# Two-layer trunk: gated scan, windowed attention and top-k routed experts

A Trainium2 kernel in Tile, and a series of changes to it. Each change is traced through the code, then its result is given.

The kernel runs two layers over a prompt group of 1024 tokens and a sample group of 256 tokens: norm, projections, gated scan (`hgrn`), attention, output projection, then sixteen experts. The projections use float32r high and low parts, so each of their 128-deep steps is three matmuls accumulated in PSUM, which ScalarE and VectorE evacuate. The code is written as generators that `lanes` interleaves against a modelled clock, always taking the first ready one, and this interleaving fixes the order in which tiles of a tag are first written. Tile inserts the semaphores and gives slots to tiles. Counters such as `normed`, `g`, `levels` and `tails` hold one generator's code behind another's.

## The inputs

The reference program's inputs, by name, type and shape:

~~~text
x_prompt: float32 [1, 1024, 1024]
x_sample: float32 [1, 256, 1024]
norm1_w: float32 [2, 1024]
w_in: float32 [2, 1024, 4352]
lb_fwd_logits: float32 [2, 640]
lb_bwd_logits: float32 [2, 640]
hgrn_norm_w: float32 [2, 640]
w_out: float32 [2, 1024, 1024]
norm2_w: float32 [2, 1024]
w_router: float32 [2, 1024, 16]
w_gate: float32 [2, 16, 1024, 1024]
w_up: float32 [2, 16, 1024, 1024]
w_down: float32 [2, 16, 1024, 1024]
final_norm_w: float32 [1024]
~~~

## The kernel

This version passes the check below. Parts that the changes do not touch are left out, as marked.

~~~python
from contextlib import ExitStack, nullcontext
import numpy as np
import concourse.bass as bass
import concourse.tile as tile
from concourse import mybir
from concourse.masks import make_identity
F32 = mybir.dt.float32
F32R = mybir.dt.float32r
I32 = mybir.dt.int32
U32 = mybir.dt.uint32
AF = mybir.ActivationFunctionType
OP = mybir.AluOpType
AX = mybir.AxisListType
PSUM = bass.MemoryType.PSUM
DRAM = bass.MemoryType.DRAM
P = 128
D = 1024
DEPTH = 2
HH, HK = 5, 128
HW = 640
AW = 384
NEXP = 16
EPS = 1e-6
NEG = -1.0e30
MAGIC = 0x5F3759DF
# ... lines 26 to 49 left out
def ap_of(a, extra, dims):
    return bass.AP(tensor=a.tensor, offset=a.offset + extra, ap=[list(a.ap[0])] + [list(d) for d in dims])
class Group:
    def __init__(self, name, nt, unit, cap):
        self.name, self.nt, self.unit, self.cap = name, nt, unit, cap
        self.T = nt // P
        self.NC = nt // P
        self.split = min(self.T, 4)
def trunk_kernel(tc, I, O, dbg=None):
    nc = tc.nc
    st = ExitStack()
    dbg = dbg or {}
    with st:
        Body(tc, nc, I, O, dbg).run()
class Lane:
    def __init__(self, gen, ready):
        self.gen, self.ready = gen, ready
# ... lines 67 to 69 left out
    def __init__(self, body, real, per_elem, least):
        self.body, self.real, self.per_elem, self.least = body, real, per_elem, least
        self.free = 0.0
# ... lines 73 to 87 left out
    def __init__(self, body, nc):
        self.real = nc
        self.vector = Engine(body, nc.vector, 1.04, 70.0)
        self.scalar = Engine(body, nc.scalar, 0.9, 60.0)
    def __getattr__(self, name):
        return getattr(self.real, name)
class Body:
    def __init__(self, tc, nc, I, O, dbg):
        self.tc, self.I, self.O, self.dbg = tc, I, O, dbg
        self.nc = Issuer(self, nc)
        self.clock = self.dep = self.end = 0.0
        self.splits_of = {}
    def lanes(self, tasks, n=None):
        tasks = list(tasks)
        n = n or len(tasks)
        active = []
        while active or tasks:
            while len(active) < n and tasks:
                active.append(Lane(tasks.pop(0)(), self.clock))
            ready = [a for a in active if a.ready <= self.clock]
            if not ready:
                yield Wait(min(a.ready for a in active) - self.clock)
                continue
            lane = ready[0]
            self.dep = self.end = self.clock
            try:
                d = next(lane.gen)
            except StopIteration:
                active.remove(lane)
                continue
            if isinstance(d, Wait):
                lane.ready = self.clock + d
            elif d:
                lane.ready = max(self.end, self.clock) + d
            yield 0.0
    def after_all(self):
        self.dep = max(self.dep, self.end)
    def run_all(self, *gens):
        for d in self.lanes([lambda g=g: g for g in gens]):
            self.clock += d
    def run_until(self, state, keys, *gens):
        for d in self.lanes([lambda g=g: g for g in gens]):
            self.clock += d
            if all(state[k] for k in keys):
                break
    @staticmethod
    def seq(*gens):
        for g in gens:
            yield from g
# ... lines 137 to 148 left out
    def tr(self, out, src):
        k = src.shape[0]
        ins = self.nc.tensor.transpose(out, src, self.ident[:k, :k])
        self.clock += 112.0
        self.dep = self.end = self.clock + 100.0
        return ins
    def rsqrt(self, ss, n, scale, pool):
        nc = self.nc
        v = pool.tile([P, 4], F32, name="rsv")[:, :n]
        y = pool.tile([P, 4], F32, name="rsy")[:, :n]
        t = pool.tile([P, 4], F32, name="rst")[:, :n]
        xh = pool.tile([P, 4], F32, name="rsx")[:, :n]
# ... lines 161 to 171 left out
    def rms(self, outs, xs, w_row, pool, junk=None, spare=False):
        nc = self.nc
        n = len(xs)
        ss = pool.tile([P, 4], F32, name="nss")[:, :n]
# ... lines 176 to 187 left out
    def transpose_split(self, src, H, L, tp, name="tp"):
        nc = self.nc
        for q in range(2):
            t = tp.tile([P, 4, P], F32, name=name)
            for j in range(4):
                c = (4 * q + j) * P
                self.tr(t[:, j], src[:, c:c + P])
            self.split_from(t, H[:, 4 * q:4 * q + 4], L[:, 4 * q:4 * q + 4])
    def split_from(self, src, H, L):
        nc = self.nc
        self.hsplit = nc.scalar.activation(H, src, AF.Copy)
        self.after_all()
        self.lsplit = nc.vector.tensor_tensor(L, src, H.bitcast(F32), OP.subtract)
    def wblk(self, seg, pools, kc=4, after=None, queues=None):
        return self.wparts(self.wload(seg, pools, kc, queues), pools, after)
    def wload(self, seg, pools, kc=4, queues=None):
        rp, nr = pools[:2]
        raws = []
        for k0 in range(0, 8, kc):
            raw = rp.tile([P, kc, seg.shape[-1]], F32, name="raw", bufs=nr)
            q = queues[k0 // kc] if queues else self.nc.sync
            q.dma_start(raw, seg[P * k0:P * (k0 + kc), :].rearrange("(k p) f -> p k f", p=P))
            raws.append(raw)
        return raws
    def wparts(self, raws, pools, after=None):
        nc = self.nc
        wp, nh = pools[2:]
        out = []
        for i, raw in enumerate(raws):
            H = wp.tile(list(raw.shape), F32R, name="wH", bufs=nh)
            L = wp.tile(list(raw.shape), F32R, name="wL", bufs=nh)
            a, b = after[min(i, len(after) - 1)] if after else (None, None)
            with self.behind(a):
                h = nc.scalar.activation(H, raw, AF.Copy).ins
            with self.behind(b):
                self.splits = [h, nc.vector.tensor_tensor(L, raw, H.bitcast(F32), OP.subtract).ins]
            out.append((raw, H, L))
            self.splits_of[id(out[-1])] = self.splits
        return out
    def behind(self, ins):
        return self.tc.issue_after(ins.ins) if ins is not None else nullcontext()
    def mm3(self, out, lhs, rhs):
        nc = self.nc
        for k in range(8):
            self.mm(out, lhs(k, 0), rhs(k, 0), start=k == 0, stop=False)
            self.mm(out, lhs(k, 0), rhs(k, 1), start=False, stop=False)
            self.mm(out, lhs(k, 1), rhs(k, 0), start=False, stop=k == 7)
    def mm3y(self, out, lhs, rhs, order=range(8), stop=True):
        for i, k in enumerate(order):
            self.mm(out, lhs(k, 0), rhs(k, 0), start=i == 0, stop=False)
            self.mm(out, lhs(k, 0), rhs(k, 1), start=False, stop=False)
            self.mm(out, lhs(k, 1), rhs(k, 0), start=False, stop=stop and i == 7)
            if i % 2 and i < 7:
                yield 0.0
    @staticmethod
    def wop(blk, c0, n):
        kc = 8 // len(blk)
        return lambda k, s: blk[k // kc][1 + s][:, k % kc, c0:c0 + n]
    @staticmethod
    def top(hT, t0, n):
        return lambda k, s: hT[s][:, k, t0:t0 + n]
    @staticmethod
    def rows_of(src, n):
        return bass.AP(tensor=src.tensor, offset=src.offset, ap=[[0, P], [1, n]])
    def row_bcast(self, pool, src, n, name, bufs=1, queue=None):
        t = pool.tile([P, n], F32, name=name, bufs=bufs)
        (queue or self.nc.sync).dma_start(t, self.rows_of(src, n))
        return t
    def run(self):
        tc, nc, I, O = self.tc, self.nc, self.I, self.O
        with ExitStack() as ctx:
            self.cp = ctx.enter_context(tc.tile_pool(name="const", bufs=1))
            dr = ctx.enter_context(tc.tile_pool(name="scratch", bufs=1, space=DRAM))
            self.sm = ctx.enter_context(tc.tile_pool(name="small", bufs=3))
            for nm in ("mm", "tp", "lv", "sc"):
                setattr(self, nm + "p", ctx.enter_context(tc.tile_pool(name=nm, bufs=2, space=PSUM)))
            self.ident = self.cp.tile([P, P], F32, name="ident")
            make_identity(nc.real, self.ident)
            gp, gs = Group("p", 1024, 512, 128), Group("s", 256, 256, 32)
            self.groups = (gp, gs)
            for g, nm in ((gp, "x_prompt"), (gs, "x_sample")):
                g.xin = I[nm].rearrange("b s d -> (b s) d")
                g.xb = dr.tile([g.nt, D], F32, name="xb" + g.name)
                g.xn = dr.tile([g.nt, D], F32, name="xn" + g.name)
                g.vg = dr.tile([g.nt, 2 * HW], F32, name="vg" + g.name)
                g.qkv = dr.tile([g.nt, 3, 3, P], F32, name="qkv" + g.name)
                g.ob = dr.tile([3, g.nt, 132], F32, name="ob" + g.name)
                g.mb = [[dr.tile([g.unit, n], F32, name=f"mb{g.name}{u}{k}") for k, n in enumerate((4 * P, P))]
                        for u in range(g.nt // g.unit)]
                g.out = O["y_" + nm[2:]].rearrange("b s d -> (b s) d")
            self.next_rows()
            self.load_next(gs.xin, (nc.sync, nc.scalar))
            for l in range(DEPTH):
                with ExitStack() as rt:
                    self.rp = rt.enter_context(self.pool("route"))
                    self.mixers(l)
                    self.moe(l)
            self.nx.close()
    def next_rows(self):
        self.nx = ExitStack()
        self.nxt = self.nx.enter_context(self.pool("next", "right")).tile([P, 2, D], F32, name="nx")
    def load_next(self, src, queues):
        for i in range(2):
            queues[i].dma_start(self.nxt[:, i], src[P * i:P * i + P, :])
    def norm_next(self, w, junk):
        for i in range(2):
            x = self.nxt[:, i]
            self.rms([x], [x], w, self.sm, junk)
    def pool(self, name, side="left"):
        return self.tc.tile_pool(name=name, bufs=1, reuse_waits="tile", side=side)
    def constants(self):
        nc, I, cp = self.nc, self.I, self.cp
        self.cmask = cp.tile([P, 168], U32, name="cmask")
        nc.sync.dma_start(self.cmask, I["c_cmask"])
        self.quad = cp.tile([P, 5 + NEXP], F32, name="quad")
        nc.sync.dma_start(self.quad, I["c_quad"])
        self.lb, self.oml = {}, {}
        for d, nm in (("f", "lb_fwd_logits"), ("b", "lb_bwd_logits")):
            t = cp.tile([P, 2, HH], F32, name="lbt")
            nc.sync.dma_start(t, I[nm].rearrange("l (h k) -> k l h", k=HK))
            m = cp.tile([P, HH], F32, name="lbm")
# ... lines 309 to 312 left out
            s = cp.tile([P, HH], F32, name="lbs")
            nc.vector.tensor_tensor(s, t[:, 0], t[:, 1], OP.add)
            nc.vector.reciprocal(s, s)
            lb = cp.tile([P, HH], F32, name="lb" + d)
            om = cp.tile([P, HH], F32, name="om" + d)
# ... lines 318 to 320 left out
    def mixers(self, l):
        gp, gs = self.groups
        nc, tc = self.nc, self.tc
        pool = self.pool
        with ExitStack() as left, ExitStack() as right:
            proj, projs, blk = ExitStack(), ExitStack(), ExitStack()
            hTp = self.new_hT(gp, proj.enter_context(pool("hTp")))
            hTs = self.new_hT(gs, projs.enter_context(pool("hTs")))
            rw, wa, sp = (blk.enter_context(pool(n)) for n in ("rawA", "wA", "stage"))
            state = dict(normed=0, all_normed=0, v=0, g=0, s=0, best=0, started=0, turned=0, multiplied=0, ended=0,
                         projected=0, attended=0, scanned=0, loaded=0, p=0, merged=0)
            wp = (rw, 2, wa, 4)
            with pool("norm1", "right") as xp:
                w1 = xp.tile([P, D], F32, name="w1")
                nc.sync.dma_start(w1, self.rows_of(self.I["norm1_w"][l], D))
                junk = xp.tile([P, D], F32, name="junk")
# ... lines 337 to 347 left out
                projecting = self.project(l, hTs, hTp, sp, wp, first, state, 2)
                self.run_until(state, ("all_normed",), projecting, self.norm_in(l, gp, hTp, xp, w1, junk, state))
                if l == 0:
                    self.constants()
            self.nx.close()
            wb = right.enter_context(pool("wB", "right"))
            self.wb, self.heads = wb, {}
            self.head_raw = rw, "raw", 2
            gs.next, gp.next = gp, None
            gp.ps, gp.ps_name, gs.ps, gs.ps_name = self.mmp, "mm", self.lvp, "lv"
            for j in range(3):
                self.load_head(l, gs, 0, j)
            def sample_hgrn():
                with pool("hgrns", "right") as hg:
                    yield from self.hgrn(l, gs, hTs, hg, ready=state)
            self.run_all(sample_hgrn(), projecting)
            blk.close()
            projs.close()
            weights = []
            scan = dict(levels=0, first=0, tails=0)
            attn = ExitStack()
            orw = right.enter_context(pool("orw", "right"))
            def after_projections():
                proj.close()
                op = left.enter_context(pool("wout"))
                weights.append(tuple(op.tile([P, 8, D], F32R, name=n) for n in ("oH", "oL")))
                state["projected"] = 1
            def prompt_hgrn(pool):
                yield from self.hgrn(l, gp, hTp, pool, after_projections, scan)
                state["scanned"] = 1
            def attention():
                yield from self.attention((gp, gs), attn.enter_context(pool("attn", "right")), 3, scan)
                attn.close()
                state["attended"] = 1
            def load_weights():
                yield from self.out_weights(l, orw, weights, state)
                state["loaded"] = 1
            def sample_rest(pools, consts):
                yield from self.until(state, "p", 8)
                yield from self.out_proj(l, gs, pools, weights[0], consts, state)
            with pool("hgrn", "right") as hg:
                self.head_raw = hg, "wr", 1
                loading = load_weights()
                gens = [attention(), prompt_hgrn(hg), loading]
                self.run_until(state, ("scanned", "attended"), *gens)
            with pool("turned", "right") as tu, pool("normed", "right") as no, pool("mixed", "right") as mi, \
                    pool("tail", "right") as wo:
                consts = self.tail_consts(l, wo)
                pools = tu, no, mi, wo
                self.run_all(loading, self.out_proj(l, gp, pools, weights[0], consts, state),
                             self.topk_merged(l, gp, no, state), sample_rest(pools, consts))
    def new_hT(self, g, pool):
        return tuple(pool.tile([P, 8, g.nt], F32R, name=n) for n in ("hTh", "hTl"))
    def norm_in(self, l, g, hT, xp, w1, junk, state):
        src = g.xin if l == 0 else g.xb
        i0 = 0
        for n in (2, 2, 4):
            xs = []
            for i in range(i0, i0 + n):
                x = xp.tile([P, D], F32, name="x", bufs=7)
                self.nc.sync.dma_start(x, src[P * i:P * (i + 1), :])
                xs.append(x)
            yield 2500.0
            self.rms(xs, xs, w1, self.sm, junk)
            yield 150.0
            for x in xs:
                c = slice(P * i0, P * (i0 + 1))
                self.transpose_split(x, hT[0][:, :, c], hT[1][:, :, c], self.tpp)
                i0 += 1
                state["normed"] = i0
                state["all_normed"] = int(i0 == g.T)
                yield 0.0
    def blocks(self, l):
        w_in = self.I["w_in"][l]
        v = [("v", b, w_in[:, 3 * HW + 320 * b:3 * HW + 320 * b + 320]) for b in range(4)]
        return v + [("qkv", j, w_in[:, 5 * HW + AW * j:5 * HW + AW * j + AW]) for j in range(3)]
    def project(self, l, hTs, hTp, pool, wp, first, state, ahead):
        gp, gs = self.groups
        blocks = self.blocks(l)
        nw = self.row_bcast(pool, self.I["hgrn_norm_w"][l], HW, "nw")
        parts = {0: first}
        order = [(b, gs) for b in range(ahead)] + [(b, gp) for b in range(ahead)]
        order += [(b, g) for b in range(ahead, len(blocks)) for g in (gs, gp)]
        def get(b):
            if b < len(blocks) and b not in parts:
                parts[b] = self.wblk(blocks[b][2], wp)
        order.remove((3, gs))
        order = [(b, g, range(g.T)) for b, g in order]
        n = order.index((2, gp, range(gp.T)))
        order[n:n + 1] = [(2, gp, range(0, 4)), (3, gs, range(gs.T)), (2, gp, range(4, 8))]
        for b, g, tiles in order:
            get(b)
            for i in tiles:
                if g is gp:
                    yield from self.until(state, "normed", min(i + 1 + 1, g.T))
                    if b >= ahead - 1 and i == 4:
                        get(b + 1)
                kind, part, _ = blocks[b]
                hT = hTs if g is gs else hTp
                if kind == "v":
                    yield from self.value_tile(g, hT, parts[b], part, i, pool, nw)
                else:
                    yield from self.qkv_tile(g, hT, parts[b], part, i, pool)
                yield 0.0
            if g is gs and b in (1, 3):
                state["v" if b == 1 else "g"] = 1
    def value_tile(self, g, hT, blk, b, i, pool, nw):
        nc = self.nc
        ps = self.mmp.tile([P, 320], F32, name="mm")
        yield from self.mm3y(ps, self.top(hT, P * i, P), self.wop(blk, 0, 320))
        o = pool.tile([P, 320], F32, name="vgo", bufs=3)
# ... lines 459 to 465 left out
    def qkv_tile(self, g, hT, blk, j, i, pool):
        nc = self.nc
        ps = self.mmp.tile([P, AW], F32, name="mm")
        yield from self.mm3y(ps, self.top(hT, P * i, P), self.wop(blk, 0, AW))
        o = pool.tile([P, 6, 64], F32, name="qo", bufs=2)
        nc.scalar.activation(o.rearrange("p a b -> p (a b)"), ps, AF.Copy, scale=0.125 if j == 0 else 1.0)
        if j < 2:
            rt = pool.tile([P, 4, 8], F32, name="rot", bufs=2)
            nc.sync.dma_start(rt.rearrange("p a b -> p (a b)"), self.I["c_rot"][P * i:P * i + P, :])
            ta = pool.tile([P, 6, 2, 8], F32, name="ra", bufs=2)
            tb = pool.tile([P, 6, 2, 8], F32, name="rb", bufs=2)
# ... lines 477 to 484 left out
    def hgrn(self, l, g, hT, pool, after=None, state=None, ready=None):
        NU = g.nt // g.unit
        tasks = []
        state = state or dict(levels=0, first=0, tails=0)
        ready = ready or dict(v=1, g=1)
        for h in range(HH):
            hd = dict(h=h, units={}, state=state, ready=ready, after=after if h == HH - 1 else None)
            for u in range(NU):
                tasks.append(lambda hd=hd, u=u: self.hgrn_task(l, g, hd, u, NU, hT, pool))
        yield from self.lanes(tasks, 2)
    @staticmethod
    def until(state, key, n):
        while state[key] < n:
            yield Wait(500.0)
    def load_head(self, l, g, h, j):
# ... lines 500 to 505 left out
        H = wp.tile([P, 8, P], F32R, name="wH", bufs=3)
        L = wp.tile([P, 8, P], F32R, name="wL", bufs=3)
        rp, nm, bufs = self.head_raw
        raw = rp.tile([P, 8, P], F32, name=nm, bufs=bufs)
        nc.sync.dma_start(raw, self.I["w_in"][l][:, c0:c0 + P].rearrange("(k p) f -> p k f", p=P))
        nc.scalar.activation(H, raw, AF.Copy)
        nc.vector.tensor_tensor(L, raw, H.bitcast(F32), OP.subtract)
        self.heads.setdefault((g.name, h), []).append((None, H, L))
    def hgrn_task(self, l, g, hd, u, NU, hT, pool):
        nc, h = self.nc, hd["h"]
        if u == 0:
            hd["blk"] = self.heads[g.name, h]
            hd["T7"] = pool.tile([P, 2, g.NC], F32, name="T7", bufs=2)
        yield from self.hgrn_unit(l, g, hd, u, NU, hT, pool)
        if u < NU - 1:
            return
        while len(hd["units"]) < NU:
            yield Wait(500.0)
        S, T7, units = hd["S"], hd["T7"], hd["units"]
# ... lines 525 to 530 left out
        yield 150.0
        yield from self.until(hd["ready"], "g", 1)
        n = g.unit
        C = n // P
        tp = self.tpp
        for u in range(NU):
            A, Q, v = units[u]
            po = tp.tile([P, C, P], F32, name="tp")
# ... lines 539 to 546 left out
            ob = pool.tile([P, C, P], F32, name="hob", bufs=2 if g.name == "p" else 1)
            nc.scalar.activation(ob, po, AF.Square)
            ss = self.sm.tile([P, C], F32, name="hss")
            nc.vector.tensor_reduce(ss, ob, AX.X, OP.add)
            r = self.rsqrt(ss, C, 1.0 / HK, self.sm)
            sg = pool.tile([P, C, P], F32, name="sg", bufs=1)
# ... lines 553 to 558 left out
            yield 0.0
        hd["state"]["tails"] += 1
    def hgrn_unit(self, l, g, hd, u, NU, hT, pool):
        nc, mm, tp, lv = self.nc, self.mmp, self.tpp, self.lvp
        h, blk, T7 = hd["h"], hd["blk"], hd["T7"]
        n = g.unit
        C = n // P
        t0 = u * n
        state, i = hd["state"], h * NU + u
        yield from self.until(state, "first", i)
        yield from self.until(state, "tails", (i - 3) // NU + 1)
        qk = pool.tile([P, 2, n], F32, name="qk")
        Q = pool.tile([P, 2, n], F32, name="Q", bufs=3 if NU > 1 else 2)
        K = pool.tile([P, 2, n], F32, name="K", bufs=2)
        T0 = pool.tile([P, 2, n], F32, name="T0", bufs=1)
        TT = pool.tile([P, 2 * n], F32, name="TT")
        for j in range(3):
            t = g.ps.tile([P, n], F32, name=g.ps_name)
            yield from self.mm3y(t, self.wop([blk[j]], 0, P), self.top(hT, t0, n))
            if u == NU - 1:
                self.load_head(l, g, h + 1, j)
            if j == 0:
# ... lines 581 to 593 left out
        def tlev(lev, plane, start, dims):
            if lev == 0:
                base, nb = T0[:, 0], n
            else:
                base, nb = TT, n >> lev
                start = start + 2 * n - (4 * n >> lev)
            return ap_of(base, plane * nb + start, dims)
        def merged(X, off, B, w):
            return ap_of(X[:, 0], off, [[2 * B, w // (2 * B)], [n + B, 2], [1, B]])
        def merged_k(lev):
            km = pool.tile([P, n], F32, name="km", bufs=2)
            B = 1 << lev
            nc.scalar.activation(km.rearrange("p (a c b) -> p a c b", c=2, b=B), merged(K, 0, B, n), AF.Copy)
            return km
        def groups(t, lhs, rhs):
            for c in range(C):
                for q in range(4):
                    self.mm(t[32 * q:32 * q + 32, c], lhs(P * c + 32 * q, q), rhs(P * c + 32 * q, q),
                                     start=True, stop=True)
        def update(lev):
            B = 1 << lev
            nb = n >> lev
            h2 = nb // 2
            kf = ap_of(K[:, 0], 0, [[2 * B, h2], [1, B]])
            nc.vector.tensor_tensor(kf, kf, tlev(lev, 1, 1, [[2, h2], [0, B]]), OP.mult)
            kb = ap_of(K[:, 1], B, [[2 * B, h2], [1, B]])
            nc.vector.tensor_tensor(kb, kb, tlev(lev, 0, 0, [[2, h2], [0, B]]), OP.mult)
            qv = ap_of(Q[:, 0], 0, [[2 * B, h2], [n + B, 2], [1, B]])
            nc.vector.tensor_tensor(qv, qv, tlev(lev, 0, 1, [[2, h2], [nb - 1, 2], [0, B]]), OP.mult)
            e, o = (tlev(lev, 0, j, [[nb, 2], [2, h2]]) for j in range(2))
            if lev < 6:
                dst = tlev(lev + 1, 0, 0, [[h2, 2], [1, h2]])
            else:
                dst = T7[:, :, u * C:u * C + C]
            nc.vector.tensor_tensor(dst, e, o, OP.mult)
        if u == NU - 1 and hd["after"]:
            hd["after"]()
        lag = 150.0
        yield lag
        yield from self.until(state, "levels", i)
        ac = pool.tile([P, C, 32], F32, name="ac", bufs=2)
        t = lv.tile([P, C, 32], F32, name="lv")
# ... lines 636 to 639 left out
        for lev in range(5):
            B = 1 << lev
            t = lv.tile([P, C, 32], F32, name="lv")
# ... lines 643 to 652 left out
        t32 = lv.tile([P, C, 32], F32, name="lv")
        groups(t32, lambda o, q: K[:, q % 2, o:o + 32],
               lambda o, q: Q[:, 1 - q % 2, o + (32 if q % 2 == 0 else -32):][:, :32])
        a32 = pool.tile([P, C, 32], F32, name="a32", bufs=2)
        nc.scalar.activation(a32, t32, AF.Copy)
        yield from self.until(state, "tails", (i - 2) // NU + 1)
        yield from self.until(hd["ready"], "v", 1)
        v = pool.tile([P, C, P], F32, name="v", bufs=2)
        nc.sync.dma_start(v, g.vg[t0:t0 + n, P * h:P * h + P].rearrange("(c p) e -> p c e", p=P))
        A = pool.tile([P, C, P], F32, name="A", bufs=2)
# ... lines 663 to 667 left out
        t64 = lv.tile([P, C, P], F32, name="lv")
# ... lines 669 to 678 left out
        if NU == 1:
            yield from self.until(state, "tails", i)
        if "S" not in hd:
            hd["S"] = pool.tile([P, 2, g.NC, P], F32, name="S")
        S = hd["S"]
        for d in range(2):
            cs = [c for c in range(C) if 0 <= u * C + c + (1 - 2 * d) < g.NC]
            c0, k = cs[0], len(cs)
            tt = tp.tile([P, C, P], F32, name="tp")
            for c in cs:
                self.tr(tt[:, c], K[:, d, P * c:P * c + P])
            kt = pool.tile([P, C, P], F32, name="kt", bufs=2)
            nc.scalar.activation(kt[:, c0:c0 + k], tt[:, c0:c0 + k], AF.Copy)
            yield 150.0
            pu = tp.tile([P, C, P], F32, name="tp")
# ... lines 694 to 699 left out
    def attn_units(self, g):
# ... lines 701 to 703 left out
        def shift(j):
            lo, hi = max(0, P * j - 64), min(nt, P * j + 64)
            return ((g.name, 0, j), lo, 1, hi - lo)
        if nt == 1024:
            for u in range(T):
                units.append((0, (P * u, [[1, P]]), [shift(u), shift(u + 1)], 128 if u == 0 else 64))
            for r in range(4):
                for j in range(2):
                    units.append((1, (r + 512 * j, [[4, P]]),
                                  [((g.name, 1, r, i), r + 512 * i, 4, P) for i in range(2)], 128 * (1 - j)))
            for u in range(T):
                units.append((2, (2 * u, [[1, 2], [16, 64]]), same, 384))
        else:
            for j in range(T):
                units.append((0, (P * j, [[1, P]]),
                              [((g.name, 0, i), P * i, 1, P) for i in range(2)], 128 * (1 - j)))
            for u in range(T):
                units.append((1, (2 * u, [[1, 2], [4, 64]]), same, 384))
            for u in range(T):
                units.append((2, (8 * u, [[1, 8], [16, 16]]), same, 512))
        return units
    def attention(self, groups, pool, width, scan):
        nc, I, sc_ps, tp = self.nc, self.I, self.scp, self.tpp
        am = pool.tile([P, 640], F32, name="am")
# ... lines 728 to 738 left out
        def transposed(src, name, bufs):
            n = src.shape[0]
            t = tp.tile([P, P], F32, name="tp")
            self.tr(t[:, :n], src)
            o = pool.tile([P, P], F32, name=name, bufs=bufs)
            nc.scalar.activation(o[:, :n], t[:, :n], AF.Copy)
            return o
        tiles = {}
        def unit(g, gi, qspec, kspec, m0):
            if kspec == "same":
                r = pool.tile([P, 3, P], F32, name="qkvr", bufs=3)
                rows_dma(g, r, 0, 3, gi, qspec)
                keys = [dict(n=P, k=r[:, 1], v=r[:, 2])]
            else:
                r = pool.tile([P, 1, P], F32, name="qr", bufs=3)
                rows_dma(g, r, 0, 1, gi, qspec)
                keys = []
                for name, k0, stride, n in kspec:
                    if name not in tiles:
                        kv = pool.tile([P, 2, P], F32, name="kv", bufs=5)
                        rows_dma(g, kv[:n], 1, 2, gi, (k0, [[stride, n]]))
                        tiles[name] = dict(n=n, k=kv[:n, 0], v=kv[:n, 1])
                    keys.append(tiles[name])
            yield 2500.0
            for k in keys:
# ... lines 764 to 767 left out
            W = sum(k["n"] for k in keys)
            cuts, c = [], 0
            for k in keys:
                cuts.append((c, k["n"], k))
                c += k["n"]
            ps = [sc_ps.tile([P, W], F32, name="sc") for _ in range(2)]
# ... lines 774 to 777 left out
            sc = pool.tile([P, 2, W], F32, name="sc", bufs=3)
            o = pool.tile([P, 132], F32, name="ao", bufs=3)
            nm = self.sm.tile([P, 2], F32, name="nm")
# ... lines 781 to 789 left out
            pt = tp.tile([P, 2, len(keys), P], F32, name="tp")
            PT = pool.tile([P, 2, len(keys), P], F32, name="PT", bufs=3)
            for hd in range(2):
                for j, (c, n, k) in enumerate(cuts):
                    self.tr(pt[:n, hd, j], sc[:, hd, c:c + n])
            if all(n == P for c, n, k in cuts):
                nc.scalar.activation(PT, pt, AF.Copy)
            else:
                for j, (c, n, k) in enumerate(cuts):
                    nc.scalar.activation(PT[:n, :, j], pt[:n, :, j], AF.Copy)
            yield 150.0
            po = tp.tile([P, P], F32, name="tp")
            for j, (c, n, k) in enumerate(cuts):
                for hd in range(2):
                    s = slice(64 * hd, 64 * hd + 64)
                    self.mm(po[s], k["v"][:, s], PT[:n, hd, j], start=j == 0, stop=j == len(keys) - 1)
            oT = pool.tile([P, P], F32, name="qT", bufs=3)
            nc.scalar.activation(oT, po, AF.Copy)
            yield 150.0
            po = tp.tile([P, P], F32, name="tp")
# ... lines 810 to 820 left out
        def paced(i, u):
            yield from self.until(scan, "first", min(10, int(i * 0.4)))
            yield from unit(*u)
        tasks = [lambda i=i, u=u: paced(i, u) for i, u in enumerate(units)]
        yield from self.lanes(tasks, width)
    def out_weights(self, l, pool, weights, state):
        nc = self.nc
        raws = []
        def load(i):
            k, c = i // 2, 512 * (i % 2)
            raw = pool.tile([P, 512], F32, name="or", bufs=8)
            nc.sync.dma_start(raw, self.I["w_out"][l][P * k:P * k + P, c:c + 512])
            raws.append(raw)
        for i in range(8):
            load(i)
        yield from self.until(state, "projected", 1)
        H, L = weights[0]
        for i in range(16):
            at = (slice(None), i // 2, slice(512 * (i % 2), 512 * (i % 2) + 512))
            nc.scalar.activation(H[at], raws[i], AF.Copy)
            self.after_all()
            nc.vector.tensor_tensor(L[at], raws[i], H[at].bitcast(F32), OP.subtract)
            if i < 8:
                load(i + 8)
            yield 400.0
    def tail_consts(self, l, pool):
        nc = self.nc
        w2 = self.row_bcast(pool, self.I["norm2_w"][l], D, "w2", queue=nc.gpsimd)
        self.rev = pool.tile([P, P], F32, name="rev")
        nc.gpsimd.dma_start(self.rev, self.I["c_rev"])
        wr = pool.tile([P, 9, NEXP], F32, name="wr")
        nc.vector.memset(wr[:, 8], 0.0)
        nc.gpsimd.dma_start(wr[:, 0:8], self.I["w_router"][l].rearrange("(k p) e -> p k e", p=P))
        wc = self.w2c = self.rp.tile([P, 8], F32, name="wc")
        nc.sync.dma_start(wc, self.I["norm2_w"][l].rearrange("(k p) -> p k", p=P))
        nc.vector.tensor_tensor(wr[:, 0:8], wr[:, 0:8], wc[:, :, None].to_broadcast([P, 8, NEXP]), OP.mult)
        for g in self.groups:
            parts = g.T // g.split
            g.aff = (self.rp if parts == 1 else pool).tile([16 if parts == 1 else 48, P * g.split], F32, name="aff" + g.name)
            if parts > 1:
                nc.vector.memset(g.aff, 0.0)
        return w2, wr
    def out_proj(self, l, g, pools, wo, consts, done):
        tc, nc, I, sm, mm, tp = self.tc, self.nc, self.I, self.sm, self.mmp, self.tpp
        w2, wr = consts
        turned, normed, mixed, rowp = pools
        xsrc = g.xin if l == 0 else g.xb
        aff = g.aff
        until = self.until
        light = g.name == "s"
        def row_tile(i):
            rows = slice(P * i, P * i + P)
            n = done["started"]
            done["started"] += 1
            yield from until(done, "turned", n - 1)
            mx = mixed.tile([P, D], F32, name="mix", bufs=2)
            u, r0 = divmod(P * i, g.unit)
            for mb, c in zip(g.mb[u], (slice(0, 4 * P), slice(4 * P, HW))):
                nc.sync.dma_start(mx[:, c], mb[r0:r0 + P, :])
            ob = mixed.tile([P, 3, 132], F32, name="obr", bufs=2)
            nc.sync.dma_start(ob, g.ob[:, rows, :].rearrange("g t c -> t g c"))
            yield from until(done, "ended", n - 2)
            x2 = rowp.tile([P, D], F32, name="x2", bufs=3)
            nc.sync.dma_start(x2, xsrc[rows, :])
            yield 3000.0
            m, lsum = ob[:, :, 128:130], ob[:, :, 130:132]
            M = sm.tile([P, 2], F32, name="aM")
            nc.vector.tensor_tensor(M, m[:, 0], m[:, 1], OP.max)
            nc.vector.tensor_tensor(M, M, m[:, 2], OP.max)
            w = sm.tile([P, 3, 2], F32, name="aw")
# ... lines 891 to 894 left out
            t = sm.tile([P, 3, 2], F32, name="at")
# ... lines 896 to 904 left out
            yield 300.0
            yield from until(done, "multiplied", n - 1)
            mT = tuple(turned.tile([P, 8, P], F32R, name=nm, bufs=2) for nm in ("mTh", "mTl"))
            for q in ((0, 4), (5, 3), (4, 1)):
                t = tp.tile([P, 4, P], F32, name="tp")
# ... lines 910 to 914 left out
            yield 150.0
            yield from until(done, "loaded", 1)
            for c in range(2):
                ps = mm.tile([P, 512], F32, name="mm")
# ... lines 919 to 927 left out
            yield 600.0
            yield from until(done, "ended", n - 1)
            xn = normed.tile([P, D], F32, name="xn", bufs=2)
            xT = normed.tile([P, 8, P], F32, name="xT", bufs=2)
            for q in range(2):
                t = tp.tile([P, 4, P], F32, name="tp")
# ... lines 934 to 936 left out
            ss = sm.tile([P, 1], F32, name="nss1")
# ... lines 938 to 951 left out
            if late:
                yield from until(done, "merged", 1)
            with self.behind(self.merged if late else None):
                lt = self.scp.tile([P, P], F32, name="sc")
# ... lines 956 to 961 left out
            lg = self.scp.tile([P, NEXP], F32, name="sc")
            self.mm(lg, xT[:, 0], self.quad[:, 5:5 + NEXP])
            nm = sm.tile([P, 1], F32, name="rm")
            nc.vector.tensor_reduce(nm, lg, AX.X, OP.max)
            nc.vector.scalar_tensor_tensor(nm, nm, -1.0, r, op0=OP.mult, op1=OP.mult)
            e = sm.tile([P, NEXP], F32, name="re")
            s = sm.tile([P, 1], F32, name="rsum")
# ... lines 969 to 975 left out
            t = self.scp.tile([48, P], F32, name="sc")[32 * part:32 * part + NEXP]
# ... lines 977 to 981 left out
    def store(self, out, src):
        self.nc.gpsimd.dma_start(out, src)
    def topk_rounds(self, aff, val, ind):
        nc = self.nc
        n = val.shape[1]
        bufs = (aff, self.lvp.tile(list(aff.shape), F32, name="lv"))
# ... lines 988 to 1001 left out
    def topk_merged(self, l, g, pool, done):
        nc, rp, cap = self.nc, self.rp, g.cap
        yield from self.until(done, "p", g.T)
        val = pool.tile([48, cap], F32, name="val")
        ind = pool.tile([48, cap], U32, name="ind")
        yield from self.topk_rounds(g.aff, val, ind)
        self.near_best = self.near
        vi = pool.tile([48, cap], F32, name="vi")
        nc.vector.tensor_copy(vi, ind)
        done["best"] = 1
        t = self.lvp.tile([P, 2, 48], F32, name="lv")
        self.tr(t[:, 0], val)
        self.tr(t[:, 1], vi)
        A = rp.tile([P, 2, NEXP], F32, name="cA")
        B = rp.tile([P, 2, NEXP], F32, name="cB")
        nc.scalar.activation(A, t[:, :, 0:NEXP], AF.Copy)
        nc.vector.tensor_copy(B[:, 0], t[:, 0, 32:48])
        nc.vector.tensor_scalar(B[:, 1], t[:, 1, 32:48], float(P * g.split), None, op0=OP.add)
        yield 150.0
        t = self.lvp.tile([P, 2, NEXP], F32, name="lv")
        self.mm(t.rearrange("p a e -> p (a e)"), self.rev, B.rearrange("p a e -> p (a e)"))
        self.merged = self.last_mm
        done["merged"] = 1
        more = pool.tile([P, NEXP], U32, name="more")
        nc.vector.tensor_tensor(more, t[:, 0], A[:, 0], OP.is_gt)
        nc.vector.copy_predicated(A[:, 1], more, t[:, 1])
        g.idx = rp.tile([P, NEXP], I32, name="idx" + g.name)
        self.chosen = nc.vector.tensor_copy(g.idx, A[:, 1])
        nc.vector.copy_predicated(A[:, 0], more, t[:, 0])
        g.gate = A[:, 0]
    def topk_quads(self, g, pool):
        nc, rp, cap = self.nc, self.rp, g.cap
        val = pool.tile([NEXP, cap], F32, name="vals", bufs=1)
        ind = pool.tile([NEXP, cap], U32, name="inds", bufs=1)
# ... lines 1036 to 1038 left out
        both = pool.tile([NEXP, 2, rep, cap], F32, name="both", bufs=1)
        nc.vector.tensor_copy(both[:, 0], val[:, None, :].to_broadcast([NEXP, rep, cap]))
        nc.vector.tensor_copy(both[:, 1], ind[:, None, :].to_broadcast([NEXP, rep, cap]))
        t = self.scp.tile([P, 2, NEXP], F32, name="sc")
        for j in range(2):
            self.tr(t[:, j], both[:, j].rearrange("e r s -> e (r s)"))
        g.gate = rp.tile([P, NEXP], F32, name="gate" + g.name)
        idf = pool.tile([P, NEXP], F32, name="idf", bufs=1)
        nc.vector.tensor_copy(idf, t[:, 1])
        nc.vector.tensor_copy(g.gate, t[:, 0])
        tmp = pool.tile([P, 4, 4], F32, name="qtmp", bufs=1)
        nc.vector.tensor_tensor(tmp, idf.rearrange("p (a r) -> p a r", r=4),
                                self.quad[:, None, 0:4].to_broadcast([P, 4, 4]), OP.mult)
        qf = pool.tile([P, 4], F32, name="qf", bufs=1)
        nc.vector.tensor_reduce(qf, tmp, AX.X, OP.add)
        g.gidx = rp.tile([P, 4], I32, name="gidx")
        nc.vector.tensor_copy(g.gidx, qf)
        g.sidx = rp.tile([P, NEXP], I32, name="sidx")
        nc.vector.tensor_scalar(g.sidx, idf, 2.0, self.quad[:, 4:5], op0=OP.mult, op1=OP.add)
    def moe(self, l):
        tc, nc, I = self.tc, self.nc, self.I
        gp, gs = self.groups
        xs2 = gs.xb.rearrange("t (c d) -> (t c) d", d=512)
        with ExitStack() as ctx:
            self.next_rows()
            rawp = ctx.enter_context(self.pool("rawmoe", "right"))
            wp = ctx.enter_context(self.pool("wmoe"))
            ap = ctx.enter_context(tc.tile_pool(name="act", bufs=2, reuse_waits="tile"))
# ... lines 1067 to 1069 left out
            def load_rows(g, idx, name, bufs):
                t = ap.tile([P, D], F32, name=name, bufs=bufs)
                self.gather = nc.gpsimd.indirect_dma_start(out=t, out_offset=None, in_=g.xn[:, :],
                                             in_offset=bass.IndirectOffsetOnAxis(ap=idx, axis=0))
                return t
            def prep(e, xe=None):
                if xe is None:
                    xe = load_rows(gp, gp.idx[:, e:e + 1], "xe", 2)
                H = ap.tile([P, 8, P], F32R, name="xh")
                L = ap.tile([P, 8, P], F32R, name="xl")
                for q in range(2):
                    t = tpp.tile([P, 4, P], F32, name="tp")
# ... lines 1082 to 1085 left out
            def prep_s(q4):
                xe = load_rows(gs, gs.gidx[:, q4:q4 + 1], "xeS", 1)
                xs = ap.tile([P, 8, P], F32, name="xs", bufs=1)
                for q in range(2):
                    t = tpp.tile([P, 4, P], F32, name="tp")
# ... lines 1091 to 1096 left out
            def mm_s(out, n, lhs, rhs):
                for k in range(n):
                    for j in range(4):
                        self.mm(out[32 * j:32 * j + 32], lhs(j, k), rhs(j, k), start=k == 0, stop=k == n - 1)
            def glu_s(hs):
                cols = [gu[n][w] for w in range(2) for n in range(2)]
                pS = scp.tile([P, 512], F32, name="sc")
                mm_s(pS, 8, lambda j, k: xs[:, k, 32 * r:32 * r + 32], lambda j, k: cols[j][k // 4][0][:, k % 4])
                sS = ap.tile([P, 512], F32, name="sS", bufs=1)
                nc.scalar.activation(sS, pS, AF.Copy)
                t = tpp.tile([P, 4, 4, 32], F32, name="tp")
                for b in range(4):
                    self.tr(t[:, b].rearrange("p j r -> p (j r)"), sS[:, P * b:P * b + P])
                gS = ap.tile([P, 4, 2, 32], F32, name="gS", bufs=1)
                nc.scalar.activation(gS, t[:, :, 0:2], AF.Silu)
                nc.vector.tensor_tensor(hs.rearrange("p (n b) r -> p b n r", n=2), gS, t[:, :, 2:4], OP.mult)
            def down_s(ws):
                pS = scp.tile([P, 512], F32, name="sc")
                mm_s(pS, 4, lambda j, i: hs[:, 2 * i + j // 2], lambda j, i: ws[j % 2][i // 2][:, 2 * (i % 2) + j // 2])
                yS = ap.tile([P, 512], F32, name="yS", bufs=1)
# ... lines 1117 to 1122 left out
            def load_gu(e, n):
                queues = (nc.sync, nc.gpsimd) if e == 0 and n == 1 else None
                gu.append([self.wblk(I[w][l, e][:, 512 * n:512 * n + 512], wp, queues=queues if w == "w_gate" else None)
                           for w in ("w_gate", "w_up")])
# ... lines 1127 to 1138 left out
            for e in range(NEXP):
# ... lines 1140 to 1143 left out
                hT = (ap.tile([P, 8, P], F32R, name="hh"), ap.tile([P, 8, P], F32R, name="hl"))
                hs = ap.tile([P, 8, 32], F32, name="hs")
                last = e == NEXP - 1
                def load_down(n):
                    return self.wload(I["w_down"][l, e][:, 512 * n:512 * n + 512], wp)
# ... lines 1149 to 1156 left out
                for n in range(2):
                    wg, wu = gu[n]
                    pg = mmp.tile([P, 512], F32, name="mm")
                    self.mm3(pg, self.top(xT, 0, P), self.wop(wg, 0, 512))
                    pu = lvp.tile([P, 512], F32, name="lv")
                    self.mm3(pu, self.top(xT, 0, P), self.wop(wu, 0, 512))
                    sg = ap.tile([P, 512], F32, name="sgu")
# ... lines 1164 to 1172 left out
                    t = tpp.tile([P, 4, P], F32, name="tp")
# ... lines 1174 to 1180 left out
                ye = ap.tile([P, D], F32, name="ye", bufs=1)
# ... lines 1182 to 1187 left out
                for n in range(2):
                    wd = self.wparts(ws[n], wp)
                    cols = slice(512 * n, 512 * n + 512)
                    py = (mmp, lvp)[n].tile([P, 512], F32, name=("mm", "lv")[n])
# ... lines 1192 to 1204 left out
                if last:
                    self.norm_next(w, ap.tile([P, D], F32, name="xe", bufs=2))
    def final(self, rows, w, rawp, ap):
        nc, sm = self.nc, self.sm
        gp, gs = self.groups
        junk = ap.tile([P, D], F32, name="xe", bufs=2)
        blocks = []
        for i in range(0, gp.T, 2):
            x = rawp.tile([P, 2, D], F32, name="raw", bufs=8)
# ... lines 1214 to 1217 left out
        ss = ap.tile([P, 4], F32, name="nss")
        for n in range(2):
            c = slice(512 * n, 512 * n + 512)
            nc.scalar.activation(ap.tile([P, 512], F32, name="sgu"), rows[:, c], AF.Square, accum_out=ss[:, n:n + 1])
# ... lines 1222 to 1235 left out
_INS = ['x_prompt', 'x_sample', 'norm1_w', 'w_in', 'lb_fwd_logits', 'lb_bwd_logits', 'hgrn_norm_w', 'w_out',
        'norm2_w', 'w_router', 'w_gate', 'w_up', 'w_down', 'final_norm_w']
_OUTS = [('y_prompt', (1, 1024, 1024)), ('y_sample', (1, 256, 1024))]
def kernel(**inputs):
# ... lines 1240 to 1245 left out
    for name, a in given.items():
        arrays[f"in_{name}_dram"] = a
        ins[name] = nc.dram_tensor(f"in_{name}_dram", a.shape, mybir.dt.from_np(a.dtype), kind="ExternalInput").ap()
    for name, shape in _OUTS:
        outs[name] = nc.dram_tensor(f"out_{name}_dram", shape, F32, kind="ExternalOutput").ap()
# ... lines 1251 to 1255 left out
~~~

## The check

Each version is built for the chip and then run in the instruction-level simulator with its race detector on. The run must end, and the outputs must be finite and agree with the reference within bounds. A version can fail by a data race (a PSUM bank conflict among them), a semaphore race, a deadlock, NaN or inf, wrong values, a read of memory that it has not written, or a refusal by the build. The simulator fills memory that was never written with NaN and refuses most reads of bytes that still belong to an earlier tile. Tile gives a tile its slot at its first write; tiles of one tag take their slots in the order in which the code first writes them, while other ready work may be reordered; a deadlock over slots is found when the kernel is built.

## Change 1, to the kernel above

This one passes the check and is taken as given; some later changes start from it.

~~~diff
--- before.py
+++ after.py
@@ -366,11 +366,10 @@
             weights = []
             scan = dict(levels=0, first=0, tails=0)
             attn = ExitStack()
-            orw = right.enter_context(pool("orw", "right"))
             def after_projections():
                 proj.close()
                 op = left.enter_context(pool("wout"))
-                weights.append(tuple(op.tile([P, 8, D], F32R, name=n) for n in ("oH", "oL")))
+                weights.append((op,) + tuple(op.tile([P, 8, D], F32R, name=n) for n in ("oH", "oL")))
                 state["projected"] = 1
             def prompt_hgrn(pool):
                 yield from self.hgrn(l, gp, hTp, pool, after_projections, scan)
@@ -380,11 +379,12 @@
                 attn.close()
                 state["attended"] = 1
             def load_weights():
-                yield from self.out_weights(l, orw, weights, state)
+                yield from self.until(state, "projected", 1)
+                yield from self.out_weights(l, *weights[0])
                 state["loaded"] = 1
             def sample_rest(pools, consts):
                 yield from self.until(state, "p", 8)
-                yield from self.out_proj(l, gs, pools, weights[0], consts, state)
+                yield from self.out_proj(l, gs, pools, weights[0][1:], consts, state)
             with pool("hgrn", "right") as hg:
                 self.head_raw = hg, "wr", 1
                 loading = load_weights()
@@ -394,7 +394,7 @@
                     pool("tail", "right") as wo:
                 consts = self.tail_consts(l, wo)
                 pools = tu, no, mi, wo
-                self.run_all(loading, self.out_proj(l, gp, pools, weights[0], consts, state),
+                self.run_all(loading, self.out_proj(l, gp, pools, weights[0][1:], consts, state),
                              self.topk_merged(l, gp, no, state), sample_rest(pools, consts))
     def new_hT(self, g, pool):
         return tuple(pool.tile([P, 8, g.nt], F32R, name=n) for n in ("hTh", "hTl"))
@@ -415,8 +415,8 @@
                 self.transpose_split(x, hT[0][:, :, c], hT[1][:, :, c], self.tpp)
                 i0 += 1
                 state["normed"] = i0
-                state["all_normed"] = int(i0 == g.T)
                 yield 0.0
+        state["all_normed"] = 1
     def blocks(self, l):
         w_in = self.I["w_in"][l]
         v = [("v", b, w_in[:, 3 * HW + 320 * b:3 * HW + 320 * b + 320]) for b in range(4)]
@@ -431,13 +431,9 @@
         def get(b):
             if b < len(blocks) and b not in parts:
                 parts[b] = self.wblk(blocks[b][2], wp)
-        order.remove((3, gs))
-        order = [(b, g, range(g.T)) for b, g in order]
-        n = order.index((2, gp, range(gp.T)))
-        order[n:n + 1] = [(2, gp, range(0, 4)), (3, gs, range(gs.T)), (2, gp, range(4, 8))]
-        for b, g, tiles in order:
+        for n, (b, g) in enumerate(order):
             get(b)
-            for i in tiles:
+            for i in range(g.T):
                 if g is gp:
                     yield from self.until(state, "normed", min(i + 1 + 1, g.T))
                     if b >= ahead - 1 and i == 4:
@@ -676,8 +672,6 @@
         update(6)
         state["levels"] = i + 1
         yield lag
-        if NU == 1:
-            yield from self.until(state, "tails", i)
         if "S" not in hd:
             hd["S"] = pool.tile([P, 2, g.NC, P], F32, name="S")
         S = hd["S"]
@@ -823,25 +817,24 @@
             yield from unit(*u)
         tasks = [lambda i=i, u=u: paced(i, u) for i, u in enumerate(units)]
         yield from self.lanes(tasks, width)
-    def out_weights(self, l, pool, weights, state):
+    def out_weights(self, l, pool, H, L):
         nc = self.nc
         raws = []
         def load(i):
             k, c = i // 2, 512 * (i % 2)
-            raw = pool.tile([P, 512], F32, name="or", bufs=8)
+            raw = pool.tile([P, 512], F32, name="or", bufs=2)
             nc.sync.dma_start(raw, self.I["w_out"][l][P * k:P * k + P, c:c + 512])
             raws.append(raw)
-        for i in range(8):
-            load(i)
-        yield from self.until(state, "projected", 1)
-        H, L = weights[0]
+        load(0)
+        load(1)
+        yield 3000.0
         for i in range(16):
             at = (slice(None), i // 2, slice(512 * (i % 2), 512 * (i % 2) + 512))
             nc.scalar.activation(H[at], raws[i], AF.Copy)
             self.after_all()
             nc.vector.tensor_tensor(L[at], raws[i], H[at].bitcast(F32), OP.subtract)
-            if i < 8:
-                load(i + 8)
+            if i < 14:
+                load(i + 2)
             yield 400.0
     def tail_consts(self, l, pool):
         nc = self.nc
~~~

## Change 2, on top of change 1

~~~diff
--- before.py
+++ after.py
@@ -415,8 +415,8 @@
                 self.transpose_split(x, hT[0][:, :, c], hT[1][:, :, c], self.tpp)
                 i0 += 1
                 state["normed"] = i0
+                state["all_normed"] = int(i0 == g.T)
                 yield 0.0
-        state["all_normed"] = 1
     def blocks(self, l):
         w_in = self.I["w_in"][l]
         v = [("v", b, w_in[:, 3 * HW + 320 * b:3 * HW + 320 * b + 320]) for b in range(4)]
@@ -431,9 +431,13 @@
         def get(b):
             if b < len(blocks) and b not in parts:
                 parts[b] = self.wblk(blocks[b][2], wp)
-        for n, (b, g) in enumerate(order):
+        order.remove((3, gs))
+        order = [(b, g, range(g.T)) for b, g in order]
+        n = order.index((2, gp, range(gp.T)))
+        order[n:n + 1] = [(2, gp, range(0, 4)), (3, gs, range(gs.T)), (2, gp, range(4, 8))]
+        for b, g, tiles in order:
             get(b)
-            for i in range(g.T):
+            for i in tiles:
                 if g is gp:
                     yield from self.until(state, "normed", min(i + 1 + 1, g.T))
                     if b >= ahead - 1 and i == 4:
@@ -672,6 +676,8 @@
         update(6)
         state["levels"] = i + 1
         yield lag
+        if NU == 1:
+            yield from self.until(state, "tails", i)
         if "S" not in hd:
             hd["S"] = pool.tile([P, 2, g.NC, P], F32, name="S")
         S = hd["S"]
~~~

The change sets `all_normed` with the last normalised tile, places sample block 3 between the halves of prompt block 2 in `project`, and makes sample heads wait on `tails` before `S`. Two things are to be checked: whether `wA`'s four slots per tag hold block 2 until its second half has been issued, and whether the head that must advance `tails` can always reach its tail.

A block has two parts, since `kc=4` splits eight chunks, so it holds two of the four `wH` and two of the four `wL` slots in `wA`. Block 2 is fetched at `i == 4` of prompt block 1, after the last use of block 0. Block 3 is fetched by `get(b)` before its sample tiles, after the last use of block 1. Blocks 2 and 3 fill 2 + 2 slots, and block 4 is fetched only at `i == 4` of prompt block 3, behind prompt tiles 4 to 7 of block 2. Block 2 keeps its slots long enough.

Head `i` waits for `tails` to reach `i`, so the tail of head `i - 1`, with `po` and the reads of `S`, comes earlier in the code, and one `S` is live for one slot. That tail waits for `g`. `project` sets `g` after sample block 3; its own wait is on `normed`, already 8 when `run_until` breaks, and `lanes` steps it whenever no head is ready. Head 0 asks for `tails` of 0, which holds at once, and each tail then frees the next head.

Verdict: it passes the check.

Result: the version passed the check.

## Change 3, on top of change 1

~~~diff
--- before.py
+++ after.py
@@ -415,8 +415,8 @@
                 self.transpose_split(x, hT[0][:, :, c], hT[1][:, :, c], self.tpp)
                 i0 += 1
                 state["normed"] = i0
+                state["all_normed"] = int(i0 == g.T)
                 yield 0.0
-        state["all_normed"] = 1
     def blocks(self, l):
         w_in = self.I["w_in"][l]
         v = [("v", b, w_in[:, 3 * HW + 320 * b:3 * HW + 320 * b + 320]) for b in range(4)]
~~~

The change sets `all_normed` inside `norm_in`'s loop, as the last tile is issued, instead of after the loop ends. Two things are to be checked: whether every use of `x`, `w1` and `junk` has been issued when `run_until` breaks and `norm1` closes, and whether the resulting interleaving of `projecting` and `sample_hgrn` lets every head's `S` and `tp` tiles get their slots.

`self.rms(xs, xs, w1, self.sm, junk)` stands before the loop over its batch, and `transpose_split` of the eighth tile stands before the new line. Every use of `x`, `w1` and `junk` is issued at the break, so `norm1` closes properly.

The break comes in the step that makes `normed` 8, and prompt tile 6 of block 0 needs that 8, so `projecting` is no further. Sample block 3, which sets `g`, ends at least 2 + 8 + 2 + 8 + 2 = 22 tiles of 24 matmuls later. `run_all(sample_hgrn(), projecting)` lists the heads first, so `projecting` gets only their pauses, such as `lag` of 150.0, and their polls. Head 0 stops at `until(hd["ready"], "g", 1)`, with its tail's reads of `S` still to be issued. Head 1 needs `levels` 1, `tails` 0 and `v`, none of them behind `g`, and issues both its `pu` tiles ahead of head 0's `po`.

Those two `pu` hold 2 of 2 `tp` slots until they drain into head 1's `S`. That `S` waits for the one slot, held by head 0's `S` until its tail reads it. The tail's `po` waits for a `tp` slot, and the circle is closed.

Verdict: it deadlocks.

Result: the version deadlocked.

~~~text
DeadlockException: Deadlock detected!
Tile rot_3099 (needed by I-3100, InstDMACopy from kernel.py::470) is waiting for a slot of tag 'rot' (without tag= or offset=, a tile's tag is its name) of pool 'stage' (bufs=2); all of that tag's slots are held by rot_2982, rot_3048.
Tile v_2335 (needed by I-2336, InstDMACopy from kernel.py::657) is waiting for a slot of tag 'v' (without tag= or offset=, a tile's tag is its name) of pool 'hgrns' (bufs=2); all of that tag's slots are held by v_1121, v_1354.
Tile S_1419 (needed by I-1435, InstActivation from kernel.py::85) is waiting for a slot of tag 'S' (without tag= or offset=, a tile's tag is its name) of pool 'hgrns' (bufs=1); all of that tag's slots are held by S_1197.
[cut]
~~~

## Change 4, on top of change 2

~~~diff
--- before.py
+++ after.py
@@ -676,8 +676,6 @@
         update(6)
         state["levels"] = i + 1
         yield lag
-        if NU == 1:
-            yield from self.until(state, "tails", i)
         if "S" not in hd:
             hd["S"] = pool.tile([P, 2, g.NC, P], F32, name="S")
         S = hd["S"]
~~~

The change removes the wait in `hgrn_unit` that held a sample head, before its `S` tile, until the tails of all earlier heads were issued. Two things are to be checked: whether the single `S` slot can be released to the next head while `tp` tiles are taken in code order, and whether the remaining `tails` waits suffice for the two-slot `Q`, `A` and `v`.

`S` has one slot in `hgrns` and `tp` has two. `run_until` breaks on the tile that makes `normed` 8, with `projecting` no further than prompt tile 6 of block 0, so the end of sample block 3, which sets `g`, is at least 2 + 8 + 2 + 4 + 2 = 18 tiles of 24 matmuls away. `run_all` lists `sample_hgrn()` first, so `projecting` gets only the heads' pauses, such as `lag` of 150.0, and their polls. Head 0 stops at `until(hd["ready"], "g", 1)` with its tail's reads of `S` still to be issued. Head 1 needs `levels` 1, `tails` 0 and `v`, and issues `pu` for `d` 0 and 1 ahead of head 0's `po`.

The two `pu` take both `tp` slots and must drain into head 1's `S`. That `S` waits for head 0's, released only after the tail's reads. The tail's `po` waits for a `tp` slot, so none of the three can move.

For `Q`, `A` and `v`, `lanes(tasks, 2)` keeps two heads live and each tag has two slots, so those counts fit. Their slots are freed by the same tails, which never run, and the build ends in a deadlock.

Verdict: it deadlocks.

Result: the version deadlocked.

~~~text
DeadlockException: Deadlock detected!
Tile rot_3130 (needed by I-3131, InstDMACopy from kernel.py::474) is waiting for a slot of tag 'rot' (without tag= or offset=, a tile's tag is its name) of pool 'stage' (bufs=2); all of that tag's slots are held by rot_3058, rot_3094.
Tile v_2215 (needed by I-2216, InstDMACopy from kernel.py::661) is waiting for a slot of tag 'v' (without tag= or offset=, a tile's tag is its name) of pool 'hgrns' (bufs=2); all of that tag's slots are held by v_1121, v_1354.
Tile S_1419 (needed by I-1435, InstActivation from kernel.py::85) is waiting for a slot of tag 'S' (without tag= or offset=, a tile's tag is its name) of pool 'hgrns' (bufs=1); all of that tag's slots are held by S_1197.
[cut]
~~~
